# A change to a kernel

A Trainium2 kernel in raw Bass. Each change is traced through the code before it is run; then its result is given, and at the end why.

## The inputs

From the reference program:

~~~python
D_MODEL = 1024
BATCH = 1
SEQ = 2048
DEPTH = 1
DEC_BATCH = 1
DEC_SEQ = 512
PAST_LEN = 128
GRID_W = 64
ATT_HEADS = 8
ATT_HEAD_DIM = 64
D_ATT = ATT_HEADS * ATT_HEAD_DIM
WIN_ROWS = 8
WIN_COLS = 16
SSM_HEADS = 8
SSM_HEAD_DIM = 64
D_SSM = SSM_HEADS * SSM_HEAD_DIM
SSM_GROUPS = 2
D_STATE = 128
D_CONV = 5
CHUNK = 128
D_MIX = D_ATT + D_SSM
CONV_CH = D_SSM + 2 * SSM_GROUPS * D_STATE
D_IN_PROJ = 3 * D_ATT + D_SSM + CONV_CH + 2 * SSM_HEADS
D_FF = ((8 * D_MODEL + 3 * 256 - 1) // (3 * 256)) * 256
EPS = 1e-6
kernel_name = 'hymba_natten_ssd_encoder'
_drawn_inputs = setup_inputs
def setup_inputs(seed: int = 0) -> dict:
    key = jax.random.key(seed)
    ks = jax.random.split(key, 24)
    f32 = jnp.float32
    L = DEPTH
    def nrm(k, shape, scale):
        return jax.random.normal(k, shape, f32) * scale
    def gain(k, shape):
        return 1.0 + 0.05 * jax.random.normal(k, shape, f32)
    def dt_bias(k):
        u = jax.random.uniform(k, (L, SSM_HEADS), f32)
        dt = jnp.exp(u * (math.log(0.1) - math.log(0.001)) + math.log(0.001))
        return dt + jnp.log(-jnp.expm1(-dt))
    return {
        'x_prompt': jax.random.normal(ks[0], (BATCH, SEQ, D_MODEL), f32),
        'x_sample': jax.random.normal(ks[1], (DEC_BATCH, DEC_SEQ, D_MODEL), f32),
        'norm1_w': gain(ks[2], (L, D_MODEL)),
        'w_in': nrm(ks[3], (L, D_MODEL, D_IN_PROJ), D_MODEL ** -0.5),
        'q_norm_w': gain(ks[4], (L, ATT_HEAD_DIM)),
        'k_norm_w': gain(ks[5], (L, ATT_HEAD_DIM)),
        'rpb': nrm(ks[6], (L, ATT_HEADS, 2 * WIN_ROWS - 1, 2 * WIN_COLS - 1), 0.1),
        'conv_w': nrm(ks[7], (L, D_CONV, CONV_CH), D_CONV ** -0.5),
        'conv_b': nrm(ks[8], (L, CONV_CH), 0.01),
        'dt_bias_f': dt_bias(ks[9]),
        'dt_bias_b': dt_bias(ks[10]),
        'A_log_f': jnp.log(jax.random.uniform(ks[11], (L, SSM_HEADS), f32, 1.0, 16.0)),
        'A_log_b': jnp.log(jax.random.uniform(ks[12], (L, SSM_HEADS), f32, 1.0, 16.0)),
        'D_skip': gain(ks[13], (L, SSM_HEADS)),
        'ssm_norm_w': gain(ks[14], (L, D_SSM)),
        'w_out': nrm(ks[15], (L, D_MIX, D_MODEL), D_MIX ** -0.5),
        'norm2_w': gain(ks[16], (L, D_MODEL)),
        'w_gate': nrm(ks[17], (L, D_MODEL, D_FF), D_MODEL ** -0.5),
        'w_up': nrm(ks[18], (L, D_MODEL, D_FF), D_MODEL ** -0.5),
        'w_down': nrm(ks[19], (L, D_FF, D_MODEL), D_FF ** -0.5),
    }
def setup_inputs(seed=0):
    import zlib
    import numpy as np
    out = dict(_drawn_inputs(seed))
    spreads = {}
    factors = {'q_norm_w': 8.0, 'k_norm_w': 8.0, 'rpb': 6.425, 'conv_b': 6.035, 'D_skip': 6.128}
    for name, (base, spread) in spreads.items():
        noise = np.random.default_rng([zlib.crc32(name.encode()), seed]).standard_normal(out[name].shape)
        drawn = base * np.exp(spread * noise) if base else spread * noise
        out[name] = __import__('jax').numpy.asarray(drawn.astype(out[name].dtype))
    for name, factor in factors.items():
        out[name] = (out[name] * factor).astype(out[name].dtype)
    return out
~~~

## The kernel

This version passes the check below. Parts that the changes do not touch are left out, as marked.

~~~python
from contextlib import ExitStack, contextmanager
import concourse.bass as bass
from concourse import mybir
ALU = mybir.AluOpType
ACT = mybir.ActivationFunctionType
AX_X = mybir.AxisListType.X
F32 = mybir.dt.float32
F32R = mybir.dt.float32r
BF16 = mybir.dt.bfloat16
P = 128
D_MODEL = 1024
D_FF = 2816
TB = 512
SEQ, DEC_SEQ = 2048, 512
T = SEQ + DEC_SEQ
NTB = T // TB
KD = D_MODEL // P
KF = D_FF // P
TT = TB // P
HEADS = 8
HEAD = 64
# ... lines 22 to 31 left out
PR, PC = 4 + 2 * WIN_ROWS - 1 + 4, 16 + 2 * WIN_COLS - 1 + 16
# ... lines 33 to 36 left out
FP = KF // 2
PAIR_TILES = [(q, q + 4) for q in range(4)] + [(q + 4, q + 8) for q in range(4, 8)] + [(q + 8, q + 10) for q in (8, 9)]
# ... lines 39 to 43 left out
    def sem(name):
        held.append(nc.alloc_semaphore(prefix + name))
        return held[-1]
# ... lines 47 to 49 left out
def split_products(pe, out, w_hi, w_lo, x_hi, x_lo, first, last, resumed=False):
# ... lines 51 to 53 left out
def in_proj_phase(nc, x, w_in, cols, qk_w, bias_pad, copies, ident_dram, w_ffn, w_down, q_s, k_s, v_s, z_s, dtT, xbcT, xcT,
# ... lines 55 to 60 left out
    LAST = D_IN_PROJ - P
    KH = KD // 2
    KX = CONV_CH // P
    HALO = D_CONV // 2
    CB = 4
    LAST_CONVS = (3, 3, 2, 2, 3, 1, 2, 0)
    OPS = 7
    with ExitStack() as ctx:
        def sb(name, shape, dt=F32):
            return ctx.enter_context(nc.sbuf_tensor("i_" + name, shape, dt))
        sem = ctx.enter_context(phase_semaphores(nc, "i_"))
        def some(name, n):
            return [sem(f"{name}{i}") for i in range(n)]
        ident = sb("ident", [P, P])
        par_cols = sb("cols", [P, KD, 8])
# ... lines 76 to 166 left out
        def convs(tb, s, conv):
            if isinstance(tb, int) and tb == NTB - 1:
                both = [(tb - 1, j) for j in range(KX)] + [(tb, j) for j in range(KX)]
                behind = [sum(LAST_CONVS[:max(0, n - 4)]) for n in (s, s + 1)]
# ... lines 171 to 176 left out
        def _(sp):
# ... lines 178 to 183 left out
            def load_slot(tb, s):
# ... lines 185 to 187 left out
                if s < 4:
                    dst = raw[:, par].rearrange("p (k c) -> p k c", k=KD)
                    src = w_src[:, :, XBC0 + 2 * P * s:XBC0 + 2 * P * (s + 1)]
                else:
                    c0, k0 = COL[s - s % 2], KH * (s % 2)
                    dst = raw[:, par].rearrange("p (k c) -> p k c", k=KH)
                    src = w_src[:, k0:k0 + KH, c0:c0 + TB]
# ... lines 195 to 224 left out
            def store(tb, s, conv):
                if s < 4:
                    for ft in (2 * s, 2 * s + 1):
                        u, w = ft % 4, tb * USES + ft // 4
                        sp.wait_ge(ev_ready[u], w + 1)
                        sp.dma_start(xbcT[ft * P:(ft + 1) * P, bass.ds(xbc_col(tb), TB)], ev[:, u]) \
                          .then_inc(ev_stored[u], 16)
                if s == 3:
                    sp.wait_ge(dt_loaded, 32)
                    sp.wait_ge(dt_ev_ready, tb + 1)
                    sp.dma_start(dtT[:, bass.ds(tb * TB, TB)], dt_ev[P - 2 * HEADS:P]).then_inc(dt_stored, 16)
                if s % 2 and s > 4:
                    store_rows(tb, s, {5: z_s, 7: v_s, 9: q_s, 11: k_s}[s])
# ... lines 238 to 261 left out
        def _(act):
# ... lines 263 to 270 left out
            def x_squares(tb, u):
                act.wait_ge(x_loaded[u], 16 * (tb + 1))
                act.wait_ge(x_sq_done, TT * tb + u)
                act.activation(junk[:], x_t[:, u], ACT.Square, accum_out=x_ss[:, u:u + 1]).then_inc(x_sq_done, 1)
            def make_rstd(tb):
                act.preload_act_table_set(LOG_EXP)
                act.wait_ge(x_sq_done, TT * (tb + 1))
                act.activation(x_ln[:], x_ss[:], ACT.Ln, scale=1.0 / D_MODEL, bias=eps[:]).then_inc(x_ln_done, 1)
                act.wait_ge(x_ln_done, tb)
                act.wait_ge(xn_done, TT * tb)
                act.activation(x_rstd[:], x_ln[:], ACT.Exp, scale=-0.5).then_inc(x_rstd_done, 1)
            def first_rstd(u):
# ... lines 283 to 285 left out
                act.activation(junk[:], x_t[:, u], ACT.Square, accum_out=x_ss[:, col]).then_inc(x_sq_done, 1)
# ... lines 287 to 290 left out
                act.activation(x_rstd[:, col], x_ln[:, col], ACT.Exp, scale=-0.5).then_inc(first_rstd_done, 1)
            def h_high(tb, u):
                tok = slice(u * P, (u + 1) * P)
                act.wait_ge(h_f_done, TT * tb + u + 1)
                act.copy(h_hi[:, :, tok], h_f[:, :, tok]).then_inc(h_hi_done, 1)
# ... lines 296 to 312 left out
            def head_rstd(tb, s, u):
                m = tb * 2 + (s - 9) // 2
                act.wait_ge(ss_done[u], m + 1)
                act.activation(ss_ln[:, u], ss[:, u], ACT.Ln, scale=1.0 / HEAD, bias=eps[:]).then_inc(ln_done[u], 1)
                act.wait_ge(ln_done[u], m + 1)
                act.activation(rstd[:, u], ss_ln[:, u], ACT.Exp, scale=-0.5).then_inc(rstd_done[u], 1)
            def token_block(tb, more, conv):
                for s in range(SLOTS):
                    if s + 1 < SLOTS or more:
                        split_slot(tb, s + 1)
                    if s < 4:
                        for ft in (2 * s, 2 * s + 1):
# ... lines 325 to 327 left out
                            act.copy(ev[:, u], acc[:, u]).then_inc(ev_ready[u], 1)
                    if s == 3:
                        act.wait_ge(dt_ready, tb + 1)
                        act.wait_ge(dt_stored, 16 * tb)
                        act.copy(dt_ev[96:P], ps_dt[96:P]).then_inc(dt_ev_ready, 1)
# ... lines 333 to 373 left out
            act.copy(dt_hi[:], dt_raw[:]).then_inc(dt_hi_done, 1)
            blocks(act, token_block)
        @block.vector
        def _(dve):
# ... lines 378 to 382 left out
            def scale_x(tb, u):
# ... lines 384 to 387 left out
                dve.tensor_scalar(x_t[:, u], x_t[:, u], x_rstd[:, u:u + 1], None, ALU.mult).then_inc(xn_done, 1)
            def gain_h(tb, u):
                dve.wait_ge(h_turned, TT * tb + u + 1)
                dve.wait_ge(h_lo_done, TT * tb)
                dve.tensor_tensor(h_f[:, :, u * P:(u + 1) * P], turn_bank(tb, u),
                                  par_cols[:, :, 0:1].broadcast_to([P, KD, P]), ALU.mult).then_inc(h_f_done, 1)
# ... lines 394 to 475 left out
        def _(pool):
# ... lines 477 to 499 left out
            def make_ops(n):
                buf = n % 2
                pool.wait_ge(ops_loaded[buf], 32 * (n // 2 + 1))
                first, second, third, fourth = (ops[:, buf, q] for q in range(4, 8))
                if n < 2 * FP:
                    a21, a11, a12, a22 = (ops[:, buf, q] for q in range(4))
                    pool.tensor_tensor(first, a21, a22, ALU.add).then_inc(ops_made, 1)
                    pool.tensor_tensor(third, a11, a21, ALU.subtract).then_inc(ops_made, 1)
                    pool.wait_ge(ops_made, 4 * n + 1)
                    pool.tensor_tensor(second, first, a11, ALU.subtract).then_inc(ops_made, 1)
                    pool.wait_ge(ops_made, 4 * n + 3)
                    pool.tensor_tensor(fourth, a12, second, ALU.subtract).then_inc(ops_made, 1)
                else:
                    b11, b12, b21, b22 = (ops[:, buf, q] for q in range(4))
                    pool.tensor_tensor(first, b12, b11, ALU.subtract).then_inc(ops_made, 1)
                    pool.tensor_tensor(third, b22, b12, ALU.subtract).then_inc(ops_made, 1)
                    pool.wait_ge(ops_made, 4 * n + 1)
                    pool.tensor_tensor(second, b22, first, ALU.subtract).then_inc(ops_made, 1)
# ... lines 518 to 520 left out
                dst = w_ops[n // 2, n % 2] if n < 2 * FP else wd_ops[n - 2 * FP]
                pool.dma_start(dst, ops[:, buf, 4:8]).then_inc(ops_stored[buf], 16)
# ... lines 523 to 552 left out
        def _(pe):
# ... lines 554 to 562 left out
            def token_block(tb, more, conv):
                pe.wait_ge(h_lo_done, TT * (tb + 1))
                for s in range(SLOTS):
                    par = s % 2
                    pe.wait_ge(slot_lo_done[par], tb * (SLOTS // 2) + s // 2 + 1)
                    if s < 4:
                        hi = w_hi[:, par].rearrange("p (k c) -> p k c", k=KD)
                        lo = w_lo[:, par].rearrange("p (k c) -> p k c", k=KD)
                        for half in range(2):
# ... lines 572 to 574 left out
                            for k in range(KD):
                                last = split_products(pe, acc[:, u], hi[:, k, c], lo[:, k, c], h_hi[:, k], h_lo[:, k],
# ... lines 577 to 585 left out
                    if s >= 4:
                        kh = s % 2
                        hi = w_hi[:, par].rearrange("p (k c) -> p k c", k=KH)
                        lo = w_lo[:, par].rearrange("p (k c) -> p k c", k=KH)
                        for u in range(TT):
                            tok = slice(u * P, (u + 1) * P)
                            if kh == 0:
                                pe.wait_ge(ev_ready[u], tb * USES + USE[s])
                            for k in range(KH):
                                last = split_products(pe, acc[:, u], h_hi[:, kh * KH + k, tok], h_lo[:, kh * KH + k, tok],
                                                      hi[:, k], lo[:, k], kh + k == 0, kh * KH + k == KD - 1)
# ... lines 597 to 608 left out
def attention_phase(nc, q_s, k_s, v_s, copies, masks, ident_dram, mixT):
    NT = 20
    COLT = 4
    BANDS = NT // COLT
    NTOK = T // P
    FIRST = [0, 1, 3, 5, 8]
    COUNT = [3, 4, 4, 3, 2]
    BIAS_ROW = [4, 0, 0, 0, 4]
    COL = [0, 8, 24, 32]
# ... lines 618 to 624 stand in the diff
    BR, BC = 16, 48
    with ExitStack() as ctx:
        def sb(name, shape, dt=F32):
            return ctx.enter_context(nc.sbuf_tensor("a_" + name, shape, dt))
        sem = ctx.enter_context(phase_semaphores(nc, "a_"))
        def some(name, n):
            return [sem(f"{name}{i}") for i in range(n)]
        ident = sb("ident", [P, P])
        qa = [sb(f"qa{i}", [P, T], F32R) for i in range(2)]
        qb = [sb(f"qb{i}", [P, T], F32R) for i in range(2)]
        ka = [sb(f"ka{i}", [P, T], F32R) for i in range(2)]
        kb = [sb(f"kb{i}", [P, T], F32R) for i in range(2)]
        v = sb("v", [P, 2, COLT * KG, HEAD])
        q_raw = sb("q_raw", [P, 2, NTOK, 2, HEAD])
        k_raw = sb("k_raw", [P, 2, NTOK, 2, HEAD])
        bias = sb("bias", [P, 2, BR, BC])
        prob = sb("prob", [P, 4, TB])
# ... lines 642 to 655 stand in the diff
        first_loaded = some("first_loaded", BANDS)
        v_loaded = some("v_loaded", 2)
        bias_loaded = some("bias_loaded", 2)
        qa_high = sem("qa_high")
        q_turned = sem("q_turned")
        k_turned = sem("k_turned")
        qa_out = sem("qa_out")
        qb_out = sem("qb_out")
        ka_out = sem("ka_out")
        kb_out = sem("kb_out")
        scored = sem("scored")
        score_seen = sem("score_seen")
        topped = sem("topped")
# ... lines 669 to 679 stand in the diff
                eng.wait_ge(s, n)
        def pairs(eng, body):
            body(0, True, False)
            with eng.Fori(1, HEADS // 2 - 1) as i:
                body(i, False, False)
            body(HEADS // 2 - 1, False, True)
        def number(head):
# ... lines 687 to 692 stand in the diff
            if a >= lag:
                return head, a - lag
            if first and head[1] == 0:
                return None
            return ((head[0], 0) if head[1] == 1 else (head[0] - 1, 1)), a - lag + NT
        block = ctx.enter_context(nc.Block())
        @block.sync
        def _(sp):
# ... lines 701 to 704 left out
            def load_qk(head):
                d = bass.ds(number(head) * HEAD, HEAD)
# ... lines 707 to 709 left out
            def load_bias(head):
                for i in range(8):
                    at = bass.ds(number(head) * (PR * PC) + (7 - i) * PC, BR * PC)
                    src = skewed[:, at].rearrange("j (r c) -> j r c", c=PC)[:, :, 0:BC]
                    sp.dma_start(bias[16 * i:16 * i + 16, head[1]], src).then_inc(bias_loaded[head[1]], 16)
            def load_v(head):
                d = bass.ds(number(head) * HEAD, HEAD)
                for c in range(COLT):
                    for r in range(4):
                        sp.dma_start(v[32 * r:32 * r + 32, head[1], c * KG:(c + 1) * KG],
                                     v_src[r, COL[c]:COL[c] + 32, :, d]).then_inc(v_loaded[head[1]], 16)
            for g in range(BANDS):
                t = slice(g * TT, (g + 1) * TT)
                for twin in range(2):
                    sp.dma_start(q_raw[:, 0, t, twin], q_src[:, t, 0:HEAD]).then_inc(first_loaded[g], 16)
                    sp.dma_start(k_raw[:, 0, t, twin], k_src[:, t, 0:HEAD]).then_inc(first_loaded[g], 16)
                if g == 0:
                    sp.dma_start(ident[:], ident_dram).then_inc(const_loaded, 16)
# ... lines 728 to 732 left out
            with sp.Fori(0, HEADS // 2 - 1) as i:
                for par in range(2):
                    head = (i, par)
                    sp.wait_ge(q_turned, BANDS * (number(head) + 1))
                    sp.wait_ge(k_turned, BANDS * (number(head) + 1))
                    load_qk((i + 1, par))
                    sp.wait_ge(topped, NT * (number(head) + 1))
                    load_bias((i + 1, par))
                    sp.wait_ge(weighed, NT * (number(head) + 1))
# ... lines 742 to 765 stand in the diff
        def _(dve):
            def out_q_low(head, g):
                n, cols, low = BANDS * number(head) + g, slice(g * TB, (g + 1) * TB), slice(HEAD, 2 * HEAD)
                dve.wait_ge(q_turned, n + 1)
                dve.wait_ge(qa_high, n + 1)
                side = qa[head[1]][low, cols].rearrange("p (t i j) -> p t i j", t=COLT, i=8)
                dve.tensor_tensor(side, by_tile(ps_q[low]), side.bitcast(F32), ALU.subtract).then_inc(qa_out, 1)
            def out_k_low(head, g):
                n, cols = BANDS * number(head) + g, slice(g * TB, (g + 1) * TB)
                wait(dve, scored, NT * (number(head) - 1))
                dve.wait_ge(ka_out, n + 1)
                dve.tensor_tensor(kb[head[1]][0:HEAD, cols], ps_k[0:HEAD].rearrange("p t c -> p (t c)"),
                                  ka[head[1]][0:HEAD, cols].bitcast(F32), ALU.subtract).then_inc(kb_out, 1)
            def add_bias(head, a):
                G, b, c = NT * number(head) + a, a // COLT, a % COLT
                rows = COUNT[b] * 4
                n = COUNT[b] * P
                if a == 0:
                    dve.wait_ge(bias_loaded[head[1]], 16 * 8 * (head[0] + 1))
                dve.wait_ge(scored, G + 1)
                wait(dve, p_turned, G - 3)
                dve.sem_inc(score_seen, 1)
                dve.tensor_tensor_reduce(
                    prob[:, a % 4, 0:n].rearrange("p (r c) -> p r c", c=32),
                    ps_s[a % 2][:, 0:n].rearrange("p (r c) -> p r c", c=32),
                    bias[:, head[1], BIAS_ROW[b]:BIAS_ROW[b] + rows, BIAS_COL[c]:BIAS_COL[c] + 32],
                    1.0, LOWEST, ALU.add, ALU.max, top[:, a % 4:a % 4 + 1]).then_inc(topped, 1)
            def negate(head, a):
                G = NT * number(head) + a
# ... lines 795 to 817 stand in the diff
                    ahead = not (last and par == 1)
# ... lines 819 to 844 stand in the diff
                n, cols = BANDS * number(head) + g, slice(g * TB, (g + 1) * TB)
                wait(act, scored, NT * (number(head) - 1))
# ... lines 847 to 874 stand in the diff
                for par in range(2):
                    head = (i, par)
                    ahead = not (last and par == 1)
                    at = FIRST_GROUP_AT if first and par == 0 else GROUP_AT
                    for a in range(NT):
                        late = behind(head, a, LAG_TURN, first)
                        if late:
                            out_p(*late)
                        exp(head, a)
                        if ahead and a - 3 in at:
# ... lines 885 to 898 stand in the diff
                out_p(end, a)
            store(end, BANDS - 2)
            store(end, BANDS - 1)
        @block.tensor
        def _(pe):
            def turn_q(head, g):
                n = BANDS * number(head) + g
                if isinstance(head[0], int) and head == (0, 0):
                    pe.wait_ge(first_loaded[g], 64)
                elif g == 0:
                    pe.wait_ge(qk_loaded[head[1]], 64 * (head[0] + head[1]))
                wait(pe, qa_out, n)
                for t in range(TT):
                    last = pe.transpose(ps_q[:, t], q_raw[:, head[1], g * TT + t].rearrange("p s d -> p (s d)"), ident[:])
                last.then_inc(q_turned, 1)
            def turn_k(head, g):
                n = BANDS * number(head) + g
                wait(pe, ka_out, n)
                wait(pe, kb_out, n)
                for t in range(TT):
                    last = pe.transpose(ps_k[:, t], k_raw[:, head[1], g * TT + t].rearrange("p s d -> p (s d)"), ident[:])
                last.then_inc(k_turned, 1)
            def scores(head, a):
                G, b, c, par = NT * number(head) + a, a // COLT, a % COLT, head[1]
                if a == 0:
                    pe.wait_ge(masks_set[par], 32)
                    for s in (qa_out, qb_out, ka_out, kb_out):
                        pe.wait_ge(s, BANDS * (number(head) + 1))
                wait(pe, topped, G - 1)
                rows = slice(4 * FIRST[b], 4 * (FIRST[b] + COUNT[b]))
                cols = slice(COL[c], COL[c] + 32)
                def queries(x, k):
                    return x[par][0:k, a * P:(a + 1) * P]
                def keys(x, k):
                    return x[par][0:k].rearrange("p (r c) -> p r c", c=GRID_W)[:, rows, cols]
                out = ps_s[a % 2][:, 0:COUNT[b] * P].rearrange("p (r c) -> p r c", c=32)
                pe.matmul(out, queries(qa, P), keys(ka, P), start=True, stop=False)
                pe.matmul(out, queries(qb, MASK0 + MASKS), keys(kb, MASK0 + MASKS), start=False, stop=True) \
# ... lines 937 to 943 stand in the diff
                last.then_inc(p_turned, 1)
            def weigh(head, a):
                G, b, c, par = NT * number(head) + a, a // COLT, a % COLT, head[1]
# ... lines 947 to 958 stand in the diff
                    ahead = not (last and par == 1)
# ... lines 960 to 971 stand in the diff
                            turn_k(following(head), at[a - 3])
            pe.wait_ge(const_loaded, 16)
            for g in range(BANDS):
                turn_q((0, 0), g)
                turn_k((0, 0), g)
# ... lines 977 to 985 stand in the diff
    LAST, FIRST = SEQ // P - 1, SEQ // P
    H2 = 2 * HEADS
    SMALLEST = 1.2e-38
    GH = HEADS // GROUPS
    GW = GH * HEAD
    A_, NB, E_, DT, CD, W_ = (H2 * i for i in range(6))
    KX, KB = D_SSM // P, GROUPS
    with ExitStack() as ctx:
        def sb(name, shape, dt=F32):
            return ctx.enter_context(nc.sbuf_tensor("s_" + name, shape, dt))
        sem = ctx.enter_context(phase_semaphores(nc, "s_"))
        def two(name):
            return [sem(name + "0"), sem(name + "1")]
        ident = sb("ident", [P, P])
# ... lines 1000 to 1012 left out
        def heads(x):
            return x.rearrange("p (h d) -> p h d", d=HEAD)
        def by_head(x, n=HEAD):
            return x.unsqueeze(2).broadcast_to([P, x.shape[1], n])
# ... lines 1017 to 1019 left out
        with ExitStack() as ctx1:
            def sb1(name, shape, dt=F32):
                return ctx1.enter_context(nc.sbuf_tensor("s1_" + name, shape, dt))
            def ps1(name, shape):
                return ctx1.enter_context(nc.psum_tensor("s1_" + name, shape, F32))
# ... lines 1025 to 1078 left out
            def at(c):
# ... lines 1080 to 1084 left out
            with nc.Block() as block:
                @block.sync
                def _(sp):
                    sp.dma_start(ident[:], ident_dram).then_inc(const_loaded, 16)
# ... lines 1089 to 1094 left out
                    src = xcT.rearrange("(k p) t -> p k t", p=P)
# ... lines 1096 to 1110 left out
                def _(dve):
# ... lines 1112 to 1146 left out
                    pf, px, total = sums(ps_x[0]), sums(ps_x[1]), sums(ps_b[0])
# ... lines 1148 to 1169 left out
                    def weigh_x(i, par, c):
                        dve.wait_ge(cut_done[par], i)
                        dve.tensor_copy(tab_c[:, par:par + 1], tab[:, at(c), CD:CD + 2 * H2]).then_inc(tab_out[par], 1)
# ... lines 1173 to 1187 left out
                def _(act):
# ... lines 1189 to 1200 left out
                    def out_x(i, par, c):
                        act.wait_ge(x_turned[par], i + 1)
                        act.copy(flat(x_tok[:, at(c)]), ps_x[par][:].rearrange("p k c -> p (k c)")).then_inc(x_out[par], 1)
                        act.wait_ge(s_ready[par], i)
                        act.copy(b_tok[:, par], ps_b[par][:, 0:KB].rearrange("p k c -> p (k c)")).then_inc(b_out[par], 1)
                        act.copy(sums_bf[0:H2, bass.ds(c * P, P)], ps_b[par][0:H2, KB]).then_inc(sum_high_done[par], 1)
                    def out_s(i, par, c):
                        act.wait_ge(sum_rest_done[par], i + 1)
                        act.copy(sum_mid[:, bass.ds(c * P, P)], sum_rest[:, par]).then_inc(sum_mid_done[par], 1)
                        act.wait_ge(s_ready[par], i + 1)
                        act.copy(flat(s_f[:, at(c)]), ps_s[par][0][:]).then_inc(s_out[par], 1)
                    ahead(act, out_x, out_s)
                @block.gpsimd
                def _(pool):
# ... lines 1215 to 1222 left out
                    def next_a(i, par, c):
                        if not isinstance(i, int) or i > 0:
                            pool.wait_ge(x_turned[par], i)
                        pool.tensor_copy(a_now[:, par].unsqueeze(2), a_f_b[:, :, at(c)]).then_inc(a_ready[par], 1)
                    next_a(0, 0, NCH - 1)
                    pool.wait_ge(tables_made, 1)
                    def pair(i, last):
                        c = NCH - 1 - 2 * i if last else pool.snap(NCH - 1 - 2 * i)
                        for par in range(2):
# ... lines 1232 to 1238 left out
                            pool.tensor_tensor(heads(h_cut[:, par]), heads(flat(h_b[:, at(c - par + 1)])),
                                               by_head(tab_c[:, par, HEADS:H2]), ALU.mult).then_inc(cut_done[par], 1)
# ... lines 1241 to 1284 left out
        with ExitStack() as ctx2:
            def sb2(name, shape, dt=F32):
                return ctx2.enter_context(nc.sbuf_tensor("s2_" + name, shape, dt))
            def ps2(name, shape):
                return ctx2.enter_context(nc.psum_tensor("s2_" + name, shape, F32))
# ... lines 1290 to 1309 left out
            ps_t = ps2("ps_t", [P, KX, P])
# ... lines 1311 to 1319 left out
            t_out = sem("t_out")
# ... lines 1321 to 1354 left out
            with nc.Block() as block:
                @block.sync
                def _(sp):
                    src = xcT.rearrange("(k p) t -> p k t", p=P)
                    dst = mixT.rearrange("(k p) t -> p k t", p=P)
# ... lines 1360 to 1368 left out
                    def store(i, par):
                        sp.wait_ge(t_out, chunk(i, par) + 1)
                        sp.dma_start(dst[:, K0:, bass.ds(chunk(i, par) * P, P)], gT[:, par]).then_inc(g_stored[par], 16)
# ... lines 1372 to 1467 left out
                def _(act):
                    def decays(i, par, quarters):
                        c = chunk(i, par)
                        act.wait_ge(y_ready[par], i)
                        for q in quarters:
# ... lines 1473 to 1482 left out
                            for h in range(GH):
                                at = NB + d * HEADS + g * GH + h
# ... lines 1485 to 1487 left out
                    def group_rstd(i, par):
                        act.wait_ge(gated[par], i + 1)
                        for g in range(GROUPS):
                            act.activation(junk[:, par, g], g_t[:, par, g * GW:(g + 1) * GW], ACT.Square,
                                           accum_out=ss[:, par, g:g + 1]).then_inc(sq_done[par], 1)
# ... lines 1493 to 1580 left out
def out_proj_phase(nc, mixT, w_out, x, norm_w, ident_dram, x1, h_ops):
    PAIRS = T // P // 2
    BANKS = D_MODEL // TB
    KH = KD // 2
    with ExitStack() as ctx:
        def sb(name, shape, dt=F32):
            return ctx.enter_context(nc.sbuf_tensor("o_" + name, shape, dt))
        sem = ctx.enter_context(phase_semaphores(nc, "o_"))
        def two(name):
            return [sem(name + "0"), sem(name + "1")]
        ident = sb("ident", [P, P])
# ... lines 1592 to 1690 left out
        def _(dve):
# ... lines 1692 to 1702 left out
            def scale(i, par):
                dve.wait_ge(rstd_done[par], i + 1)
                dve.wait_ge(turned[par], i)
                dve.tensor_scalar(xn[:, par], x1_t[:, par], rstd[:, par:par + 1], None, ALU.mult) \
                   .then_inc(xn_done[par], 1)
# ... lines 1708 to 1797 left out
def ffn_up_phase(nc, h_ops, w_ffn, w_ops, hid_ops):
    KH = KD // 2
    SLOTS = 7
    RING = 2 * SLOTS
# ... lines 1802 to 1804 left out
    NB = 448
    BANK = (0, 1, 2, 3, 0, 2, 3)
    QUARTER = {0: 1, 4: 2, 5: 3}
    SUM = {1: 1, 2: 2, 3: 0, 6: 3}
    C11, C12, C21, C22 = range(4)
    with ExitStack() as ctx:
        def sb(name, shape, dt=F32):
            return ctx.enter_context(nc.sbuf_tensor("u_" + name, shape, dt))
        sem = ctx.enter_context(phase_semaphores(nc, "u_"))
        def some(name, n):
            return [sem(f"{name}{i}") for i in range(n)]
# ... lines 1816 to 1847 left out
        def wait(eng, s, n):
            if not isinstance(n, int) or n > 0:
                eng.wait_ge(s, n)
        def pairs(eng, body):
            for b in range(3):
                if b == 0:
                    body(b, 0, False, False)
                lo = 1 if b == 0 else 0
# ... lines 1856 to 1867 left out
        def _(sp):
            def load_w(g, n):
                i, j, mat = g % FP, n // 2, n % 2
                if j in QUARTER:
                    src = w_ffn[i, mat, :, QUARTER[j]].rearrange("p k c -> p (k c)")
                else:
                    src = w_ops[i, mat, :, SUM[j]]
# ... lines 1875 to 1879 left out
            def put(g, j, tile):
                b, i = g // FP, g % FP
                n = BLOCK_N[b]
                return sp.dma_start(hid_ops[j, i, :, BLOCK_AT[b]:BLOCK_AT[b] + n], tile[:, 0:n])
# ... lines 1884 to 1900 left out
            for g in range(3 * FP):
                end = g == 3 * FP - 1
# ... lines 1903 to 2066 left out
        def _(pe):
# ... lines 2068 to 2087 left out
            def pair(b, g, new_h, end):
                first = isinstance(g, int) and g == 0
# ... lines 2090 to 2092 left out
def ffn_down_phase(nc, hid_ops, w_down, wd_ops, x1, y):
    SLOTS = 7
    RING = 10
    BLOCKS = ((0, 4), (4, 3), (7, 3))
    WHOLE = {0: (0, 0), 2: (1, 0), 6: (1, 1)}
    SUM = {1: 1, 3: 2, 4: 0, 5: 3}
    BANKS = (0, 1, 0, 1, 0, 1, 0)
    OUT = {2: (0, 0), 4: (1, 1), 5: (1, 0), 6: (0, 1)}
# ... lines 2101 to 2103 left out
    with ExitStack() as ctx:
        def sb(name, shape, dt=F32):
            return ctx.enter_context(nc.sbuf_tensor("d_" + name, shape, dt))
        sem = ctx.enter_context(phase_semaphores(nc, "d_"))
        def some(name, n):
            return [sem(f"{name}{i}") for i in range(n)]
        raw = sb("raw", [P, RING, 2 * TB])
        hi = sb("hi", [P, RING, 2 * TB], F32R)
        lo = sb("lo", [P, RING, 2 * TB], F32R)
# ... lines 2113 to 2141 left out
        def following(n):
            return [(b, j) for b in range(len(BLOCKS)) for j in range(SLOTS)
                    if n == min((b * SLOTS + j + 1) * FP + AFTER - 1, len(STEPS) - 1)]
# ... lines 2145 to 2166 left out
            def store(b, j):
                e = turn(b, j)
                sp.wait_ge(y_made, e + 1)
                for t, r in enumerate(rows(b, j)):
                    sp.dma_start(y[r, out_cols(j)], y_t[:, e % 2, t]).then_inc(y_stored[e % 2], 16)
# ... lines 2172 to 2322 left out
    cols = np.zeros((P, KD, 8), np.float32)
# ... lines 2324 to 2335 left out
        cols=cols, qk_rows=np.broadcast_to(qk, (P,) + qk.shape), head_rows=np.broadcast_to(heads, (P,) + heads.shape),
        ssm_gain=by_partition(np, weights["ssm_norm_w"], D_SSM // P), norm2=by_partition(np, weights["norm2_w"], KD),
        ident=np.eye(P, dtype=np.float32), ident_bf=np.eye(P).astype(mybir.dt.np(BF16)),
# ... lines 2339 to 2349 left out
~~~

## The check

Each version is built for the chip and then run in the instruction-level simulator with its race detector on. The run must end, and the outputs must be finite and agree with the reference within bounds. A version can fail by a data race, a semaphore race, a deadlock, NaN or inf, wrong values, a read of memory that it has not written, or a refusal by the build. The simulator fills memory that was never written with NaN and refuses most reads of bytes that still belong to an earlier tile.

## Change 1, to the kernel above

~~~diff
--- before.py
+++ after.py
@@ -618,7 +618,7 @@
     BIAS_COL = [16, 8, 8, 0]
     ROWS = T // GRID_W
     KG = ROWS // 4
-    LAG_TURN, LAG_PV = 2, 3
+    LAG_TURN, LAG_PV, LAG_OUT, LAG_MIX, LAG_PUT, LAG_STORE = 2, 3, 4, 6, 7, 8
     GROUP_AT = {0: 0, 4: 1, 7: 2, 10: 3, 13: 4}
     FIRST_GROUP_AT = {3 * g + 1: g for g in range(BANDS)}
     MASK0, MASKS = HEAD, 48
@@ -642,14 +642,16 @@
         probT = sb("probT", [P, 2, TT, P])
         top = sb("top", [P, 4])
         neg_top = sb("neg_top", [P, 4])
-        total = sb("total", [P, 4])
-        inv = sb("inv", [P, 4])
+        total = sb("total", [P, 2, COLT])
+        inv = sb("inv", [P, 2, COLT])
+        one = sb("one", [P, 1])
+        o_tok = sb("o_tok", [P, NT, 2, HEAD])
         outT = sb("outT", [P, T])
         ps_s = [ctx.enter_context(nc.psum_tensor(f"a_ps_s{i}", [P, TB], F32)) for i in range(2)]
         ps_p = [ctx.enter_context(nc.psum_tensor(f"a_ps_p{i}", [P, TT, P], F32)) for i in range(2)]
         ps_q = ctx.enter_context(nc.psum_tensor("a_ps_q", [P, TT, P], F32))
         ps_k = ctx.enter_context(nc.psum_tensor("a_ps_k", [P, TT, P], F32))
-        ps_o = ctx.enter_context(nc.psum_tensor("a_ps_o", [P, COLT, P], F32))
+        ps_o = [ctx.enter_context(nc.psum_tensor(f"a_ps_o{i}", [P, COLT, P], F32)) for i in range(2)]
         const_loaded = sem("const_loaded")
         masks_set = some("masks_set", 2)
         qk_loaded = some("qk_loaded", 2)
@@ -669,11 +671,13 @@
         biased = sem("biased")
         exped = sem("exped")
         inverted = sem("inverted")
-        scaled = some("scaled", 2)
         p_turned = sem("p_turned")
         p_out = sem("p_out")
         weighed = sem("weighed")
         o_out = sem("o_out")
+        one_set = sem("one_set")
+        o_turned = sem("o_turned")
+        t_out = sem("t_out")
         o_stored = some("o_stored", BANDS)
         def wait(eng, s, n):
             if not isinstance(n, int) or n > 0:
@@ -687,6 +691,11 @@
             return 2 * head[0] + head[1]
         def following(head):
             return (head[0], 1) if head[1] == 0 else (head[0] + 1, 0)
+        def band_slot(head, b):
+            return (head[1] + b) % 2
+        def band_behind(head, a, lag, first):
+            late = behind(head, a, lag, first)
+            return (late[0], late[1] // COLT) if late and late[1] % COLT == COLT - 1 else None
         def by_tile(bank):
             return bank.rearrange("p t c -> p (t c)").rearrange("p (i t j) -> p t i j", i=8, t=COLT)
         def behind(head, a, lag, first):
@@ -742,24 +751,26 @@
                     load_v((i + 1, par))
         @block.gpsimd
         def _(pool):
-            def scale(head, a):
-                G, n = NT * number(head) + a, COUNT[a // COLT] * P
-                pool.wait_ge(inverted, G + 1)
-                pool.tensor_tensor(prob[:, a % 4, 0:n], prob[:, a % 4, 0:n],
-                                   inv[:, a % 4:a % 4 + 1].broadcast_to([P, n]), ALU.mult).then_inc(scaled[1], 1)
+            def twin_q_high(head, g):
+                n, cols = BANDS * number(head) + g, slice(g * TB, (g + 1) * TB)
+                wait(pool, scored, NT * (number(head) - 1))
+                pool.wait_ge(qa_high, n + 1)
+                high = qa[head[1]][0:HEAD, cols].bitcast(F32)
+                pool.tensor_tensor(qb[head[1]][0:HEAD, cols], high, one[0:HEAD].broadcast_to([HEAD, TB]), ALU.mult).then_inc(qb_out, 1)
             def pair(i, first, last):
                 for par in range(2):
-                    head = (i, par)
-                    for a in range(NT):
-                        late = behind(head, a, 1, first)
-                        if late and late[1] % 2 == 1:
-                            scale(*late)
+                    if not (last and par == 1):
+                        for g in range(BANDS):
+                            twin_q_high(following((i, par)), g)
             for i in range(2):
                 for side, which in ((qb[i], 0), (kb[i], 1)):
                     pool.dma_start(side[MASK0:MASK0 + MASKS], masks[:, which].bitcast(F32R)) \
                         .then_inc(masks_set[i], 16)
+            pool.memset(one[:], 1.0).then_inc(one_set, 1)
+            pool.wait_ge(one_set, 1)
+            for g in range(BANDS):
+                twin_q_high((0, 0), g)
             pairs(pool, pair)
-            scale((HEADS // 2 - 1, 1), NT - 1)
             for b in range(BANDS):
                 pool.wait_ge(o_stored[b], 16 * HEADS // 2)
         @block.vector
@@ -795,23 +806,22 @@
                 dve.wait_ge(topped, G + 1)
                 dve.tensor_scalar(neg_top[:, a % 4:a % 4 + 1], top[:, a % 4:a % 4 + 1], -1.0, None, ALU.mult) \
                    .then_inc(biased, 1)
-            def invert(head, a):
-                G = NT * number(head) + a
-                dve.wait_ge(exped, G + 1)
-                dve.reciprocal(inv[:, a % 4:a % 4 + 1], total[:, a % 4:a % 4 + 1]).then_inc(inverted, 1)
-            def scale(head, a):
-                G, n = NT * number(head) + a, COUNT[a // COLT] * P
-                dve.wait_ge(inverted, G + 1)
-                dve.tensor_scalar(prob[:, a % 4, 0:n], prob[:, a % 4, 0:n], inv[:, a % 4:a % 4 + 1], None, ALU.mult) \
-                   .then_inc(scaled[0], 1)
+            def invert(head, b):
+                B, s = BANDS * number(head) + b, band_slot(head, b)
+                dve.wait_ge(exped, COLT * (B + 1))
+                dve.reciprocal(inv[:, s], total[:, s]).then_inc(inverted, 1)
             def out_band(head, b):
-                lo = HEAD * head[1]
-                dve.wait_ge(weighed, NT * number(head) + COLT * (b + 1))
-                if head[1] == 0:
-                    wait(dve, o_stored[b], 16 * head[0])
-                dst = outT[lo:lo + HEAD, b * TB:(b + 1) * TB].rearrange("p (i t j) -> p t i j", i=8, t=COLT)
-                src = ps_o[lo:lo + HEAD].rearrange("p t (i j) -> p t i j", i=8)
-                dve.tensor_copy(dst, src).then_inc(o_out, 1)
+                B, s = BANDS * number(head) + b, band_slot(head, b)
+                dve.wait_ge(weighed, COLT * (B + 1))
+                dve.wait_ge(inverted, B + 1)
+                wait(dve, o_turned, BANDS * head[0] + b + 1 - BANDS)
+                dve.tensor_tensor(o_tok[:, COLT * b:COLT * (b + 1), head[1]], ps_o[s][:, :, 0:HEAD],
+                                  inv[:, s].unsqueeze(2).broadcast_to([P, COLT, HEAD]), ALU.mult).then_inc(o_out, 1)
+            def put(i, b):
+                dve.wait_ge(o_turned, BANDS * i + b + 1)
+                wait(dve, o_stored[b], 16 * i)
+                dst = outT[:, b * TB:(b + 1) * TB].rearrange("p (i t j) -> p t i j", i=8, t=COLT)
+                dve.tensor_copy(dst, ps_o[band_slot((i, 1), b)][:].rearrange("p t (i j) -> p t i j", i=8)).then_inc(t_out, 1)
             def pair(i, first, last):
                 for par in range(2):
                     head = (i, par)
@@ -819,26 +829,27 @@
                     at = FIRST_GROUP_AT if first and par == 0 else GROUP_AT
                     for a in range(NT):
                         add_bias(head, a)
-                        late = behind(head, a, 1, first)
-                        if late:
-                            invert(*late)
                         negate(head, a)
-                        if late and late[1] % 2 == 0:
-                            scale(*late)
                         if ahead and a - 4 in at:
                             out_q_low(following(head), at[a - 4])
                         if ahead and a - 5 in at:
                             out_k_low(following(head), at[a - 5])
-                        late = behind(head, a, LAG_PV, first)
-                        if late and late[1] % COLT == COLT - 1:
-                            out_band(late[0], late[1] // COLT)
+                        late = band_behind(head, a, LAG_OUT, first)
+                        if late:
+                            invert(*late)
+                            out_band(*late)
+                        late = band_behind(head, a, LAG_PUT, first)
+                        if late and late[0][1] == 1:
+                            put(late[0][0], late[1])
             for g in range(BANDS):
                 out_q_low((0, 0), g)
                 out_k_low((0, 0), g)
             pairs(dve, pair)
             end = (HEADS // 2 - 1, 1)
-            invert(end, NT - 1)
+            put(end[0], BANDS - 2)
+            invert(end, BANDS - 1)
             out_band(end, BANDS - 1)
+            put(end[0], BANDS - 1)
         @block.scalar
         def _(act):
             def out_q_high(head, g):
@@ -847,28 +858,25 @@
                 act.wait_ge(q_turned, n + 1)
                 act.copy(qa[head[1]][:, cols].rearrange("p (t i j) -> p t i j", t=COLT, i=8), by_tile(ps_q[:])) \
                    .then_inc(qa_high, 1)
-            def twin_q_high(head, g):
-                n, cols = BANDS * number(head) + g, slice(g * TB, (g + 1) * TB)
-                act.wait_ge(qa_high, n + 1)
-                act.copy(qb[head[1]][0:HEAD, cols], qa[head[1]][0:HEAD, cols].bitcast(F32)).then_inc(qb_out, 1)
             def out_k(head, g):
                 n, cols = BANDS * number(head) + g, slice(g * TB, (g + 1) * TB)
                 wait(act, scored, NT * (number(head) - 1))
                 act.wait_ge(k_turned, n + 1)
                 act.copy(ka[head[1]][:, cols], ps_k[:].rearrange("p t c -> p (t c)")).then_inc(ka_out, 1)
             def exp(head, a):
-                G, n = NT * number(head) + a, COUNT[a // COLT] * P
+                G, n, s, c = NT * number(head) + a, COUNT[a // COLT] * P, band_slot(head, a // COLT), a % COLT
                 act.wait_ge(biased, G + 1)
-                wait(act, inverted, G - 3)
+                if c == 0:
+                    wait(act, inverted, BANDS * number(head) + a // COLT - 1)
                 act.activation(prob[:, a % 4, 0:n], prob[:, a % 4, 0:n], ACT.Exp, bias=neg_top[:, a % 4:a % 4 + 1],
-                               accum_out=total[:, a % 4:a % 4 + 1]).then_inc(exped, 1)
+                               accum_out=total[:, s, c:c + 1]).then_inc(exped, 1)
             def out_p(head, a):
                 G, n = NT * number(head) + a, COUNT[a // COLT]
                 act.wait_ge(p_turned, G + 1)
                 wait(act, weighed, G - 1)
                 act.copy(probT[:, a % 2, 0:n], ps_p[a % 2][:, 0:n]).then_inc(p_out, 1)
             def store(head, b):
-                act.wait_ge(o_out, BANDS * number(head) + b + 1)
+                act.wait_ge(t_out, BANDS * head[0] + b + 1)
                 act.dma_start(mixT[bass.ds(head[0] * P, P), b * TB:(b + 1) * TB], outT[:, b * TB:(b + 1) * TB]) \
                    .then_inc(o_stored[b], 16)
             def pair(i, first, last):
@@ -885,14 +893,12 @@
                             out_q_high(following(head), at[a - 3])
                         if ahead and a - 4 in at:
                             out_k(following(head), at[a - 4])
-                            twin_q_high(following(head), at[a - 4])
-                        late = behind(head, a, LAG_PV + 2, first)
-                        if late and late[0][1] == 1 and late[1] % COLT == COLT - 1:
-                            store(late[0], late[1] // COLT)
+                        late = band_behind(head, a, LAG_STORE, first)
+                        if late and late[0][1] == 1:
+                            store(*late)
             for g in range(BANDS):
                 out_q_high((0, 0), g)
                 out_k((0, 0), g)
-                twin_q_high((0, 0), g)
             pairs(act, pair)
             end = (HEADS // 2 - 1, 1)
             for a in range(NT - LAG_TURN, NT):
@@ -937,7 +943,7 @@
                   .then_inc(scored, 1)
             def turn_p(head, a):
                 G = NT * number(head) + a
-                pe.wait_ge(scaled[a % 2], (NT // 2) * number(head) + a // 2 + 1)
+                pe.wait_ge(exped, G + 1)
                 wait(pe, p_out, G - 1)
                 for j in range(COUNT[a // COLT]):
                     last = pe.transpose(ps_p[a % 2][:, j], prob[:, a % 4, j * P:(j + 1) * P], ident[:])
@@ -947,12 +953,21 @@
                 if a == 0:
                     pe.wait_ge(v_loaded[par], 16 * 16 * (head[0] + 1))
                 if c == 0:
-                    wait(pe, o_out, BANDS * number(head) + b)
+                    wait(pe, o_out, BANDS * number(head) + b - 1)
+                    if par == 1 and b > 1:
+                        pe.wait_ge(t_out, BANDS * head[0] + b - 1)
+                    elif par == 0 and b < 2:
+                        wait(pe, t_out, BANDS * head[0] + b + 4 - BANDS)
                 pe.wait_ge(p_out, G + 1)
                 for j in range(COUNT[b]):
-                    last = pe.matmul(ps_o[HEAD * par:HEAD * (par + 1), c], v[:, par, c * KG + FIRST[b] + j],
-                                     probT[:, a % 2, j], start=j == 0, stop=j == COUNT[b] - 1)
+                    last = pe.matmul(ps_o[band_slot(head, b)][:, c, 0:HEAD], probT[:, a % 2, j],
+                                     v[:, par, c * KG + FIRST[b] + j], start=j == 0, stop=j == COUNT[b] - 1)
                 last.then_inc(weighed, 1)
+            def turn_o(i, b):
+                pe.wait_ge(o_out, BANDS * (2 * i + 1) + b + 1)
+                for t in range(COLT):
+                    last = pe.transpose(ps_o[band_slot((i, 1), b)][:, t], o_tok[:, COLT * b + t].rearrange("p s d -> p (s d)"), ident[:])
+                last.then_inc(o_turned, 1)
             def pair(i, first, last):
                 for par in range(2):
                     head = (i, par)
@@ -960,12 +975,15 @@
                     at = FIRST_GROUP_AT if first and par == 0 else GROUP_AT
                     for a in range(NT):
                         scores(head, a)
+                        late = behind(head, a, LAG_TURN, first)
+                        if late:
+                            turn_p(*late)
                         late = behind(head, a, LAG_PV, first)
                         if late:
                             weigh(*late)
-                        late = behind(head, a, LAG_TURN, first)
-                        if late:
-                            turn_p(*late)
+                        late = band_behind(head, a, LAG_MIX, first)
+                        if late and late[0][1] == 1:
+                            turn_o(late[0][0], late[1])
                         if ahead and a - 2 in at:
                             turn_q(following(head), at[a - 2])
                         if ahead and a - 3 in at:
@@ -977,9 +995,11 @@
             pairs(pe, pair)
             end = (HEADS // 2 - 1, 1)
             weigh(end, NT - LAG_PV)
+            turn_o(end[0], BANDS - 2)
             for a in range(NT - LAG_TURN, NT):
                 turn_p(end, a)
                 weigh(end, a)
+            turn_o(end[0], BANDS - 1)
 def ssd_phase(nc, xcT, dtT, z_s, head_rows, norm_cols, tri, tri_masks, pick, ident_dram, ident_bf_dram, mixT):
     NCH = T // P
     PAIRS = NCH // 2
~~~

### Trace

1. Hunks in order.
- Lags: `LAG_OUT, LAG_MIX, LAG_PUT, LAG_STORE` = 4, 6, 7, 8.
- Buffers: `total`, `inv` become [P,2,4]; new `one`, `o_tok` [P,20,2,64]; `ps_o` becomes two banks.
- Semaphores: `scaled` goes; `one_set`, `o_turned`, `t_out` come.
- Helpers: `band_slot` = (par+b)%2, `band_behind`.
- Pool: `scale` goes; `twin_q_high` arrives, reading `qa` and `one`, writing `qb`.
- DVE: `invert` per band, `out_band` writes `o_tok`, `put` writes `outT`.
- ACT: `exp` accumulates into `total[:, s, c]`; `store` waits on `t_out`.
- PE: `turn_p` waits on `exped`; `weigh` swaps operands; new `turn_o`; `turn_p` precedes `weigh`; longer tail.

2. Space and operands. PSUM: `ps_s` 2, `ps_p` 2, `ps_q`, `ps_k`, `ps_o` 2 = 8 banks of 8. SBUF per partition: eight q/k buffers 81920 B, `v` 20480, raws 40960, `bias` 6144, `prob` 8192, `probT` 4096, `outT` 10240, `o_tok` 10240, `ident` 512: about 178.5 KiB, below 208. Pool touches SBUF only. `out_band` has one PSUM input. The `weigh` matmul takes `probT` [128,128] stationary and `v` [128,64] moving, output [128,64]. Pool now writes the F32R `qb` from F32 inputs, the same dtype pair that `out_k_low` uses on DVE; the Trainium skill does not say whether GpSimd may produce F32R, so this stays open.

3. Slots. B = 5·number+b, and B%2 = (par+b)%2, so the slot alternates with B.

4. Pool `twin_q_high`. `one` is written by `memset`, then `pool.wait_ge(one_set, 1)`. It reads `qa[0:64]` after `qa_high >= n+1`; DVE `out_q_low` writes only partitions 64 to 127. It overwrites `qb[par][0:64]` of head h+1 after `scored >= 20·h`, all scores of head h−1. The mask DMA writes partitions 64 to 111, disjoint. `scores` still waits `qb_out >= 5·(number+1)`. ACT issues the last `out_q_high` at a=16, ahead of the next head's a=0, so no cycle forms.

5. Removed waits: `scaled`, and the per-step `inverted >= G-3`.
- `prob`: `turn_p` reads after `exped >= G+1`; `add_bias` rewrites slot G%4 after `p_turned >= G-3`, which covers `turn_p`(G−4).
- `neg_top`: `negate`(G) follows `add_bias`(G), whose `p_turned >= G-3` implies `exped >= G-3`, so `exp`(G−4) has finished.
- `top`: `add_bias`(G) overwrites what `negate`(G−4) read; the same chain gives `biased >= G-3`.

6. `total` and `inv`. `invert`(B) waits `exped >= 4(B+1)`. `exp` at c=0 waits `inverted >= B-1`, covering `invert`(B−2), the last reader of that slot; c=1..3 follow on the same queue. `invert`(B) is issued at step 4B+7, after `exp`(4B+3) and before `exp`(4B+8) needs it. `out_band` waits `inverted >= B+1`. Does `invert`(B+2) overwrite `inv[:, s]` while `out_band`(B) reads? `invert`(B+2) waits only on `exped >= 4B+12`. `exp`(4B+11) on ACT follows `out_p`(4B+9) at the same step, which waits `weighed >= 4B+8`, and that is `weigh`(4B+7), band B+1, whose c=0 waited only `o_out >= B`, one short. A second chain: DVE increments after `out_band`(B) include `topped` and `biased` for 4B+8 onward, and `exp`(4B+11) waits `biased >= 4B+12`. The Trainium skill, "PSUM — Partial Sum Buffer", gives the VectorE queue as strict FIFO with increments firing on completion; the order rests on that later increment, with several DVE instructions between.

7. `ps_o` for `weigh`. At c=0 it waits `o_out >= B-1`: `out_band`(B−2), issued at DVE step 4B−1, while `weigh`(4B) sits at PE step 4B+3. Is `out_band`(B) reading bank s while PE writes bank s? PE is then on band B+1, the other bank. Four groups share a bank, but each c finishes j=0..last before the next `start`, which clears bits and not data.

8. `turn_o` reuses bank s of band B (par=1). It waits `o_out >= B+1`, covering both parities of `o_tok` and the PSUM read. It sits at PE step 4B+9; `weigh`(4B+8), the next user of bank s, sits at step 4B+11 and must wait for `put`. `t_out` counts 5i+b+1.
- par=1, b=2, i=0: waits `t_out >= 1`, `put`(0,0). b=4: 3, `put`(0,2).
- par=0, b=0, i=1: 5+0−1 = 4, `put`(0,3); slots (1+3)%2 = 0 and 0 agree.
- par=0, b=1, i=1: 5, `put`(0,4); slots 1 and 1.
- i=0, b=0,1: −1 and 0, skipped by `wait`; inside `Fori` i ≥ 1 keeps values positive.
- par=1, b=0,1 follow par=0 bands, which have no `turn_o`.

9. Cycle test around step t=4B+11. `put` sits at DVE step 4B+10, after `add_bias`(4B+10), which needs `scored >= 4B+11` (PE step 4B+10) and `p_turned >= 4B+7`; both precede `weigh` at step 4B+11. `turn_o` at PE step 4B+9 needs `out_band` at DVE step 4B+7, which needs `weigh`(4B+3) at PE step 4B+6. New PE order at step t: `turn_p`(t−2) needs `exped >= t-1` and `p_out >= t-3`, i.e. `out_p`(t−4); `weigh`(t−3) needs `out_p`(t−3), at ACT step t−1, needing `turn_p`(t−3) from PE step t−1 and `weighed >= t-4`, `weigh`(t−5). Every need points backward.

10. `o_tok`, `outT`. `out_band` waits `o_turned >= 5(i-1)+b+1`, `turn_o`(i−1,b); for i=0, b=4 the value is 0 and is skipped. `put` waits `o_stored[b] >= 16·i`; `store` at ACT step 4B+11 waits `t_out`, from DVE step 4B+10. Four stores per band give 64 = `16 * HEADS // 2`. One DMA per `o_stored[b]` is in flight, since `put` gates the next.

11. Tail, head 7, steps 0..19. A lagged band fires at a = 4b+3+lag. `out_band`: b=3 at 19, b=4 in the tail. `turn_o`: b=2 at 17, b=3 would be 21: tail has 3 and 4. `put`: b=2 at 18, tail 3 and 4. `store`: b=2 at 19, tail 3 and 4. PE tail: `weigh`(17), `turn_o`(3) needs `o_out >= 39`, DVE step 19, needing `weighed >= 156`, `weigh`(15) at step 18. `put`(3,3) then runs on bank 0 while `weigh`(18,19) writes bank 1. `weigh`(16), at step 19, waited `t_out >= 18`, `put`(3,2). `out_band`(4) needs `weighed >= 160`, met by the tail; `weigh`(17) needs `out_p`(17) from ACT step 19. The counts close.

12. Values. `ps_o[s][:, c, 0:64]` holds query × dim; `inv[:, s, c]` has the same query partitions and tile. `o_tok[:, 4b+t]` as (s d) transposes to partitions 64·par+d, columns (i j), the old `ps_o` layout, and `put` uses the old rearrangement. `turn_o` writes all 128 columns before `put` reads them. Each row total is at least 1, since the maximum gives exp(0).

13. Weighing. No fault certain on any schedule was found. Two points are less firm: Pool writing F32R (step 2) and the indirect order on `inv` (step 6). The riskiest new access is `weigh` reusing the bank that `put` reads, closed by `pe.wait_ge(t_out, BANDS * head[0] + b - 1)` and its par=0 twin. The forecast is a pass.

Verdict before the run: it passes the check (chance of passing: 70 in 100).

### Result

The version passed the check. It also gave the right result on a Trainium2 chip.

## Why change 1 passed

A near version failed with a data race:

~~~text
PsumBankConflict: PSUM bank conflict (core 0): DVE READ(a_ps_o) and the earlier PE WRITE(a_ps_o) both use PSUM bank 6, partitions 0-31, and nothing orders them: the earlier instruction is PE instruction #3264 and engine DVE is only synchronized with PE instructions through #3256.
Prior Instruction I-7510 :  PE Matmult out=[dt.float32@a_ps_o_set+256:[[512, 128], [1, 64]]] in=[dt.float32@a_v_set+256:[[5120, 128], [1, 64]], dt.float32@a_probT_set+384:[[1024, 128], [1, 128]]] start_tensor_calc=False stop_tensor_calc=True tile_size=(128, 128) tile_position=(0, 0)  update:S[a_weighed]++1
[cut]
~~~

From that version to this one (the hunks that bear on the fault; 4 others are left out):

~~~diff
--- before.py
+++ after.py
@@ -651,6 +652,5 @@
         ps_q = ctx.enter_context(nc.psum_tensor("a_ps_q", [P, TT, P], F32))
         ps_k = ctx.enter_context(nc.psum_tensor("a_ps_k", [P, TT, P], F32))
-        ps_o = ctx.enter_context(nc.psum_tensor("a_ps_o", [P, 2, COLT, HEAD], F32))
-        ps_t = ctx.enter_context(nc.psum_tensor("a_ps_t", [P, COLT, P], F32))
+        ps_o = [ctx.enter_context(nc.psum_tensor(f"a_ps_o{i}", [P, COLT, P], F32)) for i in range(2)]
         const_loaded = sem("const_loaded")
         masks_set = some("masks_set", 2)
@@ -813,5 +816,5 @@
                 dve.wait_ge(inverted, B + 1)
                 wait(dve, o_turned, BANDS * head[0] + b + 1 - BANDS)
-                dve.tensor_tensor(o_tok[:, COLT * b:COLT * (b + 1), head[1]], ps_o[:, s],
+                dve.tensor_tensor(o_tok[:, COLT * b:COLT * (b + 1), head[1]], ps_o[s][:, :, 0:HEAD],
                                   inv[:, s].unsqueeze(2).broadcast_to([P, COLT, HEAD]), ALU.mult).then_inc(o_out, 1)
             def put(i, b):
@@ -819,5 +822,5 @@
                 wait(dve, o_stored[b], 16 * i)
                 dst = outT[:, b * TB:(b + 1) * TB].rearrange("p (i t j) -> p t i j", i=8, t=COLT)
-                dve.tensor_copy(dst, ps_t[:].rearrange("p t (i j) -> p t i j", i=8)).then_inc(t_out, 1)
+                dve.tensor_copy(dst, ps_o[band_slot((i, 1), b)][:].rearrange("p t (i j) -> p t i j", i=8)).then_inc(t_out, 1)
             def pair(i, first, last):
                 for par in range(2):
@@ -952,14 +955,17 @@
                 if c == 0:
                     wait(pe, o_out, BANDS * number(head) + b - 1)
+                    if par == 1 and b > 1:
+                        pe.wait_ge(t_out, BANDS * head[0] + b - 1)
+                    elif par == 0 and b < 2:
+                        wait(pe, t_out, BANDS * head[0] + b + 4 - BANDS)
                 pe.wait_ge(p_out, G + 1)
                 for j in range(COUNT[b]):
-                    last = pe.matmul(ps_o[:, band_slot(head, b), c], probT[:, a % 2, j],
+                    last = pe.matmul(ps_o[band_slot(head, b)][:, c, 0:HEAD], probT[:, a % 2, j],
                                      v[:, par, c * KG + FIRST[b] + j], start=j == 0, stop=j == COUNT[b] - 1)
                 last.then_inc(weighed, 1)
             def turn_o(i, b):
                 pe.wait_ge(o_out, BANDS * (2 * i + 1) + b + 1)
-                wait(pe, t_out, BANDS * i + b)
                 for t in range(COLT):
-                    last = pe.transpose(ps_t[:, t], o_tok[:, COLT * b + t].rearrange("p s d -> p (s d)"), ident[:])
+                    last = pe.transpose(ps_o[band_slot((i, 1), b)][:, t], o_tok[:, COLT * b + t].rearrange("p s d -> p (s d)"), ident[:])
                 last.then_inc(o_turned, 1)
             def pair(i, first, last):
~~~

The weakest place is the PSUM output of `weigh`. PE writes band B+1 while DVE `out_band` reads band B, because `wait(pe, o_out, BANDS * number(head) + b - 1)` covers only band B−1 before band B+1 starts. The rule, from the Trainium skill, "PSUM — Partial Sum Buffer", and matched by the message: two engines on one bank × quadrant at once collide, even at different columns.

The near version had `ps_o` as `[P, 2, COLT, HEAD]`: 2·4·64·4 = 2048 B, one bank for both slots. Its message shows PE `Matmult` I-7510 writing `a_ps_o_set+256`, which is slot 1, c=0 (1·4·64 = 256 elements), in bank 6, unordered with a DVE read of `a_ps_o`. In the printed lines of that version `put` reads `ps_t`, so the read is `out_band`; it is on slot 0, since its read of slot 1 waits on `weighed` for that matmul. On a chip the skill page gives an error and wrong reads for this (not run).

Here `ps_o` is two tensors of `[P, COLT, P]`, 2048 B each, so `ps_o[band_slot(head, b)]` alternates banks under the same wait. That spends the bank of `ps_t`, so `turn_o` and `put` reuse the band's bank. `pe.wait_ge(t_out, BANDS * head[0] + b - 1)` and its `par == 0` twin hold `weigh` two bands later until `put` has read it; `put` itself waits on `o_turned`.

The trace in hindsight. Step 7 decided it: while `out_band`(B) reads bank s, PE writes the other bank; step 8 closed the reuse by `put`. Step 2 holds in "the same dtype pair that `out_k_low` uses": `ka[...]` is bitcast to F32 there, `ps_k` is F32 and the output is F32R. Its SBUF sum omits no large printed buffer and recounts to 182784 B. The result settles both doubts of step 13 for the checker: the build accepts Pool writing F32R `qb`, and the indirect order on `inv` in step 6 raised no race; the chip run gave right values. No step rested on left-out lines.

To carry over. When a PSUM buffer is double-buffered so that PE writes one slot while DVE reads the other, compute each slot's bytes per partition and check that the slots lie in different 2 KiB banks; when a bank gains a second use, trace the wait that holds the next PE write until the last reader has finished.
